# A change to a kernel

A Trainium2 kernel in Tile. Each change is traced through the code before it is run; then its result is given, and at the end why.

## The inputs

From the reference program:

~~~python
D_MODEL = 1024
BATCH = 1
SEQ = 1024
DEPTH = 1
DEC_BATCH = 8
DEC_SEQ = 1
PAST_LEN = 8192
PAGE_SIZE = 128
MIX_W = D_MODEL
POOL_W = MIX_W // 2
RWKV_W = MIX_W - POOL_W
POOL_WINDOWS = (2, 4, 8, 16)
N_POOL_GROUPS = len(POOL_WINDOWS)
POOL_GC = POOL_W // N_POOL_GROUPS
POOL_BUF = max(POOL_WINDOWS) - 1
HEAD_DIM = 64
N_HEADS = RWKV_W // HEAD_DIM
W_LORA = 64
A_LORA = 64
G_LORA = 128
SHIFT_W = 3 * RWKV_W + W_LORA + A_LORA + G_LORA
IN_W = POOL_W + SHIFT_W
D_FF = 4 * D_MODEL
RMS_EPS = 1e-6
GN_EPS = 64e-5
NORM_EPS = 1e-12
kernel_name = 'hymba_pool_rwkv7_decode_step'
_first_inputs = setup_inputs
_narrow_inputs = setup_inputs
~~~

The reference program's inputs, by name, type and shape:

~~~text
x_prompt: float32 [1, 1024, 1024]
x_sample: float32 [8, 1, 1024]
state_wkv: float32 [1, 8, 8, 64, 64]
state_shift: float32 [1, 8, 1, 1792]
state_pool: float32 [1, 8, 15, 512]
norm1_g: float32 [1, 1024]
w_in: float32 [1, 1024, 2304]
shift_mu: float32 [1, 1792]
pool_w: float32 [1, 4, 128, 128]
pool_scale: float32 [1, 512]
w0: float32 [1, 512]
w_lora_up: float32 [1, 64, 512]
a0: float32 [1, 512]
a_lora_up: float32 [1, 64, 512]
g_lora_up: float32 [1, 128, 512]
k_k: float32 [1, 512]
k_a: float32 [1, 512]
r_k: float32 [1, 8, 64]
ln_x_g: float32 [1, 512]
ln_x_b: float32 [1, 512]
w_out: float32 [1, 1024, 1024]
norm2_g: float32 [1, 1024]
w_up: float32 [1, 1024, 4096]
w_down: float32 [1, 4096, 1024]
norm_f_g: float32 [1024]
~~~

## The kernel

This version passes the check below. Parts that the changes do not touch are left out, as marked.

~~~python
from contextlib import ExitStack
import numpy as np
import concourse.bass as bass
from concourse import mybir
F32 = mybir.dt.float32
F32R = mybir.dt.float32r
AF = mybir.ActivationFunctionType
ALU = mybir.AluOpType
AX = mybir.AxisListType
PSUM = bass.MemoryType.PSUM
DRAM = bass.MemoryType.DRAM
P = 128
D = 1024
NP = 1024
NDEC = 8
T = NP + NDEC
BLK = [(0, 512), (512, 260), (772, 260)]
SEG = [(0, 256), (256, 256), (512, 256), (768, 264)]
HALF = [(0, 512), (512, 520)]
KT = D // P
NJ = 14
BIG = 1.0e38
LEAD = 600
LEADX = 300
LEADS = 1000
LEADW = 0
LEADE = 200
LEADI = 500
LEADJ = 500
NMA = 4
NRKV = 2
NWR = 4
NWH = 6
NX = 2
QUEUE = 1
ORDER = """R0 S0 R1 S1 I0 Q R2 C0 I1 R3 P00 P01 P02 T C1 S2 L S3 I2 R4 C2 I3 P10 R5 C3 S4 S5 I4 R6 C4 I5 R7 C5 S6 S7 I6 P11 C6 I7 P12 D"""
NBV = 4
NSEG = 4
V_G1, V_MU, V_PS, V_A0, V_KK, V_KA, V_RK, V_LG, V_LB, V_G2, V_GF, V_W0 = 0, 8, 22, 26, 30, 34, 38, 42, 46, 50, 58, 66
NVEC = 70
C_ID, C_MS, C_BO, C_CJ, C_ON, C_D = 0, 128, 256, 384, 512, 640
C_RC = C_D + 520
NCONST = C_RC + 64
def shape_constants():
    c = np.zeros((P, NCONST), np.float32)
    p = np.arange(P)
    s = p % 64
    c[:, C_ID:C_ID + 128] = np.eye(P)
    t = np.arange(64)
    c[:, C_MS:C_MS + 64] = s[:, None] < t[None, :]
    c[:, C_MS + 64:C_MS + 128] = s[:, None] <= t[None, :]
    same = (p[:, None] // 64) == (p[None, :] // 64)
    c[:, C_BO:C_BO + 128] = same
    c[:, C_CJ:C_CJ + 128] = np.eye(P) - same / 64.0
    c[:, C_ON:C_ON + 128] = 1.0
    c[:, C_D:C_D + 520] = np.arange(520) % 65 > 0
    for g, w in enumerate((2, 4, 8, 16)):
        c[:, C_RC + 16 * g:C_RC + 16 * g + 16] = 1.0 / np.minimum(w, np.arange(16) + 1)
    return c
class Unit:
    def __init__(self, hp, half):
        self.hp, self.half = hp, half
        self.nm = f"{hp}_{half}"
class Block:
    def __init__(self, n):
        self.q, self.b = n // 2 % 2, n % 2 + 2 * (n // 4)
        self.nm = f"{self.q}_{self.b}"
        self.U, self.AR, self.RB, self.BKT = {}, {}, {}, {}
def build(nc, tc, I, O, dbg=None):
    with ExitStack() as ctx:
        _build(ctx, nc, tc, I, O, dbg or {})
def _build(ctx, nc, tc, I, O, dbg):
    V, A, PE, SY, GP = nc.vector, nc.scalar, nc.tensor, nc.sync, nc.gpsimd
    def f32(ap):
        return ap.bitcast(F32)
    def act(out, in_, func=AF.Copy, bias=0.0, scale=1.0, **k):
        A.activation(out, in_, func, bias=bias, scale=scale, **k)
    def open_pool(stack, name, bufs=1, **k):
        return stack.enter_context(tc.tile_pool(name=name, bufs=bufs, **k))
    R = (slice(0, 64), slice(64, 128))
    QM = (A, GP, SY)[QUEUE]
    A.preload_act_table_set("natural_log_exp_and_others")
    cp = open_pool(ctx, "const")
    wp = open_pool(ctx, "weights")
    ps_d = open_pool(ctx, "psd", 2, space=PSUM)
    ps_m = open_pool(ctx, "psm", 2, space=PSUM)
    dr = open_pool(ctx, "scratch", space=DRAM)
    mix_d = [[dr.tile([P, HALF[i][1]], F32, name=f"mix{k}_{i}") for i in range(2)] for k in range(KT)]
    cst = cp.tile([P, NCONST], F32, name="cst")
    vec = cp.tile([P, NVEC], F32, name="vec")
    SY.dma_start(vec, I["vecs"])
    ident = cst[:, C_ID:C_ID + 128]
    MS = cst[:, C_MS:C_MS + 128]
    BO = cst[:, C_BO:C_BO + 128]
    CJ = cst[:, C_CJ:C_CJ + 128]
    ON = cst[:, C_ON:C_ON + 128]
    DM = cst[:, C_D:C_D + 520]
    col = lambda base, i: vec[:, base + i:base + i + 1]
    sm = cp.tile([P, 4], F32, name="sm")
    for i, v in enumerate((1e-6, 1e-12, 64e-5, -0.5)):
        V.memset(sm[:, i:i + 1], v)
    EPS6, EPS12, EPSG, MHALF = (sm[:, i:i + 1] for i in range(4))
    ona = cp.tile([P, 26], F32, name="ona")
    omu, oka, na0, nw0 = ona[:, 0:14], ona[:, 14:18], ona[:, 18:22], ona[:, 22:26]
    V.tensor_scalar(omu, vec[:, V_MU:V_MU + 14], -1.0, 1.0, ALU.mult, ALU.add)
    V.tensor_scalar(oka, vec[:, V_KA:V_KA + 4], -1.0, 1.0, ALU.mult, ALU.add)
    V.tensor_scalar(nw0, vec[:, V_W0:V_W0 + 4], -1.0, None, ALU.mult)
    V.tensor_scalar(na0, vec[:, V_A0:V_A0 + 4], -1.0, None, ALU.mult)
    def rstd(out, ps, ms, tmp):
        act(ms, ps, AF.Identity, bias=EPS6, scale=1.0 / D)
        act(tmp, ms, AF.Ln)
        act(out, tmp, AF.Exp, scale=-0.5)
        V.tensor_tensor(tmp, out, out, op=ALU.mult)
        V.scalar_tensor_tensor(tmp, tmp, -0.5, ms, ALU.mult, ALU.mult)
        V.scalar_tensor_tensor(out, tmp, 1.5, out, ALU.add, ALU.mult)
    def sigm(out, in_, bias, scale, last_bias=0.0):
        act(out, in_, AF.Exp, bias=bias, scale=scale)
        V.tensor_scalar(out, out, BIG, None, ALU.min)
        act(out, out, AF.Ln, bias=1.0)
        act(out, out, AF.Exp, scale=-1.0, bias=last_bias)
    def weights(src, into=None):
        out = []
        n = int(np.prod(src.shape[1:]))
        for o in range(0, n, 512):
            w = min(512, n - o)
            raw = wp.tile([P, 512], F32, tag="wr", name="wr", bufs=NWR)
            if len(src.shape) > 2:
                GP.dma_start(raw.rearrange("p (m c) -> p m c", c=P), src)
            else:
                GP.dma_start(raw[:, :w], src[:, o:o + w])
            if into:
                h, l = into
            else:
                h = wp.tile([P, 512], F32R, tag="wh", name="wh", bufs=NWH)
                l = wp.tile([P, 512], F32R, tag="wl", name="wl", bufs=NWH)
            with tc.high_priority(offset=LEADW):
                act(h[:, :w], raw[:, :w])
                V.tensor_tensor(l[:, :w], raw[:, :w], f32(h[:, :w]), op=ALU.subtract)
            out += [(h[:, c:c + P], l[:, c:c + P]) for c in range(0, w, P)]
        return out
    def gemm(ps, w, ops):
        n = 3 * len(ops)
        i = 0
        for (h, l), (mh, ml) in zip(w, ops):
            for lhs, rhs in ((h, mh), (h, ml), (l, mh)):
                PE.matmul(ps, lhs, rhs, start=i == 0, stop=i == n - 1)
                i += 1
    st_left, st_x, st_s = ExitStack(), ExitStack(), ExitStack()
    zp = open_pool(st_left, "zp", reuse_waits="tile")
    rcp = open_pool(st_left, "rcp", reuse_waits="tile")
    ps_c = open_pool(st_left, "psc", 1, space=PSUM)
    pcs = ps_c.tile([P, 512], F32, name="pcs")
    ps_i = open_pool(st_left, "psi", 1, space=PSUM)
    ps_y = open_pool(st_left, "psy", 2, space=PSUM)
    s1 = open_pool(st_s, "s1", reuse_waits="tile")
    pp = open_pool(st_x, "pp", side="right", reuse_waits="tile")
    xp = open_pool(st_x, "xp", side="right", reuse_waits="tile")
    big = lambda nm, t="u0": pp.tile([P, 536], F32, tag="p" + t, name=nm)
    X = {}
    def token_block(b):
        c0, n = SEG[b]
        xh = xp.tile([P, KT, 266], F32R, tag="xh", name=f"xh{b}", bufs=NX)
        xl = xp.tile([P, KT, 266], F32R, tag="xl", name=f"xl{b}", bufs=NX)
        rs = xp.tile([P, 266], F32, tag="rs", name=f"rs{b}", bufs=NX)
        X[b] = (xh, xl, rs)
        if b:
            for t, q in zip(X[b][:2], X[b - 1]):
                act(t[:, :, 0:2], f32(q[:, :, 256:258]))
        acc = big(f"acc{b}", "f" if b % 2 else "e")[:, :512].rearrange("p (k t) -> p k t", k=2)
        raw = []
        def parts(k):
            if b == 0:
                xr = big(f"xr{b}_{k}", ("u0", "u1", "d0", "d1")[k // 2])
            elif b == 1:
                xr = s1.tile([P, 512 if k > 2 else 520], F32, tag=("w", "a", "t", "kk")[k // 2], name=f"xr{b}_{k}")
            else:
                xr = wp.tile([P, 512], F32, tag="wr", name=f"xr{b}_{k}", bufs=NWR)
            xr = xr[:, :512].rearrange("p (k t) -> p k t", k=2)
            raw.append(xr)
            SY.dma_start(xr, I["xT"][:, k:k + 2, c0:c0 + 256])
            for i in range(2):
                x, g, h = xr[:, i, :], col(V_G1, k + i), xh[:, k + i, 2:258]
                act(h, x, scale=g)
                V.scalar_tensor_tensor(xl[:, k + i, 2:258], x, g, f32(h), ALU.mult, ALU.subtract)
        def square(k):
            xr = raw[k // 2]
            if k:
                act(xr, xr, AF.Square)
                V.tensor_tensor(acc, acc, xr, op=ALU.add)
            else:
                act(acc, xr, AF.Square)
        for k in range(0, KT, 2):
# ... lines 193 to 201 left out
        ss = (ps_i if b < 2 else ps_d).tile([P, 512], F32, tag="i" if b < 2 else "d", name=f"ss{b}")
        for i in range(2):
            PE.matmul(ss[:, :256], ON, acc[:, i, :], start=i == 0, stop=i == 1)
        if b == 3:
            xd, xg = (s1.tile([P, KT, NDEC], F32, tag=x, name=f"xd{x}") for x in ("t", "kk"))
            SY.dma_start(xd, I["xT"][:, :, NP:])
            V.tensor_tensor(xg, xd, vec[:, V_G1:V_G1 + 8].unsqueeze(2).to_broadcast([P, KT, NDEC]), op=ALU.mult)
            act(xh[:, :, 258:266], xg)
            V.tensor_tensor(xl[:, :, 258:266], xg, f32(xh[:, :, 258:266]), op=ALU.subtract)
            V.tensor_tensor(xg, xd, xd, op=ALU.mult)
            V.tensor_reduce(xd[:, 0, :], xg.rearrange("p k b -> p b k"), axis=AX.X, op=ALU.add)
            PE.matmul(ss[:, 256:264], ON, xd[:, 0, :], start=True, stop=True)
        ms, t = (s1.tile([P, 264], F32, tag="pr", name=f"{x}{b}", bufs=3) for x in ("ms", "tt"))
        with tc.high_priority(offset=LEADX if b == 2 else 0):
            rstd(rs[:, 2:n + 2], ss[:, :n], ms[:, :n], t[:, :n])
            if b:
                act(rs[:, 0:2], X[b - 1][2][:, 256:258])
        yield
    def project_block(m, w, b, use, o=2):
        n = SEG[b][1] + 2 - o
        first = m == 17 and b < 2
        ps = (ps_y if first else ps_d).tile([P, 512], F32, tag="y" if first else "d", name=f"pj{m}_{b}")
        gemm(ps[:, :n], w, [(X[b][0][:, k, o:o + n], X[b][1][:, k, o:o + n]) for k in range(KT)])
        with tc.high_priority(offset=LEADE):
            use(b, n, ps, X[b][2][:, o:])
    ahead, late = {}, {}
    def project_later():
        ws = [ahead.pop(m) for m in (16, 17)]
        for b in (2, 3):
            next(late.pop(b))
            if b == 2:
                next(late[3])
            for w, (m, use) in zip(ws, hold):
                project_block(m, w, b, use, 0)
    hold = []
    def project(m, half, use):
        if m > 15 and half:
            hold.append((m, use))
            return
        w = ahead.pop(m, None) or weights(I["w_in"][m])
        for b in (2 * half, 2 * half + 1):
            if b in late:
                with tc.high_priority(offset=LEADX):
                    next(late.pop(b))
            project_block(m, w, b, use, 0 if b else 2)
    tailU = zp.tile([P, 4, 23], F32, name="tailU")
    tailS = zp.tile([P, NJ, 9], F32, name="tailS")
    prevT = zp.tile([P, NJ, NDEC], F32, name="prevT")
    def shifted(j, half, out):
        mu = col(V_MU, j)
        def use(b, n, ps, rs):
            l0 = 256 * (b % 2)
            f = 0 if b else 2
            pr = s1.tile([P, 266], F32, tag="pr", name=f"pr{j}_{b}", bufs=3)
            V.tensor_tensor(pr[:, f:f + n], ps[:, :n], rs[:, :n], op=ALU.mult)
            act(out[:, l0:l0 + SEG[b][1]], pr[:, 2:f + n], scale=omu[:, j:j + 1])
            d = out[:, l0 + f // 2:l0 + 256]
            V.scalar_tensor_tensor(d, pr[:, 1 + f // 2:257], mu, d, ALU.mult, ALU.add)
            if b == 3:
                d = out[:, l0 + 256:l0 + 264]
                V.scalar_tensor_tensor(d, prevT[:, j, :], mu, d, ALU.mult, ALU.add)
                act(tailS[:, j, :], pr[:, 257:266])
        project(4 + j, half, use)
    wup, aup, lol = (zp.tile([P, 512], F32R, name=x) for x in ("wup", "aup", "lol"))
    glu = zp.tile([P, 512], F32, name="glu")
    Zt = {}
    def low_rank(half):
        n = HALF[half][1]
        z0 = big(f"z0{half}", "f")
        zw, za = (zp.tile([P, 520], F32R, tag=x, name=f"{x}{half}") for x in ("zw", "za"))
        z1 = zp.tile([P, 520], F32, tag="z1", name=f"z1{half}", bufs=2)
# ... lines 273 to 276 left out
        sigm(z0[0:64, :n], z0[0:64, :n], 0.0, 2.0)
        V.tensor_scalar(z0[0:64, :n], z0[0:64, :n], -2.0, 1.0, ALU.mult, ALU.add)
        for z, r, q in ((zw, R[0], R[1]), (za, R[1], R[0])):
            act(z[r, :n], z0[r, :n])
            V.tensor_tensor(z[q, :n], z0[r, :n], f32(z[r, :n]), op=ALU.subtract)
        sigm(z1[:, :n], z1[:, :n], 0.0, -1.0)
        Zt[half] = (zw, za, z1)
    def lora_up(ps, w, hp, z, r, cs):
        hcol = slice(hp * P, (hp + 1) * P)
        PE.matmul(ps, w[:, hcol], z[:, cs], start=True, stop=False)
        PE.matmul(ps, lol[r, hcol], z[r, cs], start=False, stop=True)
    dvec = zp.tile([P, 4, 5, NDEC], F32, name="dvec")
    rocol = zp.tile([P, 4, NDEC], F32, name="rocol")
    def rkv(U):
        U.k, U.r, U.v = (s1.tile([P, 520], F32, tag=x, name=f"{x}{U.nm}", bufs=NRKV) for x in "krv")
        for t, base in ((U.k, 4), (U.r, 0), (U.v, 8)):
            shifted(base + U.hp, U.half, t)
    Sf = [zp.tile([P, 2, 64], F32, name=f"Sf{q}") for q in range(2)]
    blocks = [Block(n) for n in range(8)]
    def stage1(U):
        hp, nm = U.hp, U.nm
        zw, za, _ = Zt[U.half]
        r3 = lambda x: x.rearrange("p (c t) -> p c t", t=64)
        tmp = lambda x, w=512: s1.tile([P, w], F32, tag=x, name=f"{x}{nm}")
        psm = lambda x: ps_m.tile([P, 512], F32, tag="m", name=f"{x}{nm}")
        k, r, v = U.k[:, :512], U.r[:, :512], U.v[:, :512]
        if U.half:
            for q, src in ((2, U.k), (3, U.r), (4, U.v)):
                act(dvec[:, hp, q, :], src[:, 512:520])
        pw = psm("pw")
        lora_up(pw, wup, hp, zw, R[0], slice(0, 512))
        w, a = tmp("w", 520), tmp("a", 520)
        w3 = w.rearrange("p (c t) -> p c t", t=65)
        V.memset(w3[:, :, 0:1], 0.0)
        sigm(w3[:, :, 1:65], r3(pw), nw0[:, hp:hp + 1], -1.0, MHALF)
        V.tensor_tensor_scan(w, DM, w, 0.0, ALU.mult, ALU.add)
        pa = psm("pa")
        lora_up(pa, aup, hp, za, R[1], slice(0, 512))
        sigm(a[:, :512], pa, na0[:, hp:hp + 1], -1.0)
        t, kk = tmp("t"), tmp("kk")
# ... lines 317 to 325 left out
        U.bv = rcp.tile([P, 512], F32, tag="bv", name=f"bv{nm}", bufs=NBV)
# ... lines 327 to 329 left out
        V.tensor_tensor(U.bv, pb, v, op=ALU.mult)
# ... lines 331 to 333 left out
        for i in range(2):
            cc, ls = slice(4 * i, 4 * i + 4), slice(256 * i, 256 * i + 256)
            nm = f"{hp}_{2 * U.half + i}"
            u, pair = hp % 2, hp // 2 + 2 * U.half
            B = blocks[2 * pair + i]
            B.U[u] = U
            if u == 0:
                B.AA = rcp.tile([P, 8 * 64 + 16], F32, tag="AA", name=f"AA{B.nm}", bufs=2)
                GP.memset(B.AA[:, 512:], 0.0)
                B.gam = rcp.tile([P, 2, 4], F32, tag="gam", name=f"gam{B.nm}", bufs=4)
            act(B.gam[:, u], Ep[:, cc, 64])
            A3 = B.AA[:, 256 * u:256 * u + 256].rearrange("p (c t) -> p c t", t=64)
            seg = u + 2 * i if pair % 2 else 2 * u + i
            AR, RB, BKT = B.AR[u], B.RB[u], B.BKT[u] = ARs[seg], RBs[seg], BKTs[seg]
            for h in range(2):
# ... lines 349 to 353 left out
            scs = [ps_m.tile([P, 4, 128], F32, tag="m", name=f"sc{nm}_{h}") for h in range(2)]
# ... lines 355 to 365 left out
            pt = ps_m.tile([P, 4, 128], F32, tag="m", name=f"bkt{nm}")
# ... lines 367 to 369 left out
        if u:
            for i in range(2):
                token_rows(blocks[2 * pair + i])
    def token_rows(B):
        i = B.b % 2
        B.SV = rcp.tile([P, 4, 2, 2, 64], F32, tag="SV", name=f"SV{B.nm}", bufs=2)
        S2 = B.SV.rearrange("p (c e) u h t -> p c e u h t", e=2)
        pv = ps_m.tile([P, 2, 2, 128], F32, tag="m", name=f"vt{B.nm}")
        for u in range(2):
            for c in range(2):
                PE.transpose(pv[:, c, u, :], B.U[u].v[:, 256 * i + 128 * c:256 * i + 128 * c + 128], ident)
        for h in range(2):
            for e in range(2):
                act(S2[R[1 - h], :, e, :, h, :], pv[R[e], :, :, 64 * h:64 * h + 64])
    ARs = [rcp.tile([P, 4, 2, 2, 64], F32, name=f"AR{i}") for i in range(NSEG)]
    RBs = [rcp.tile([P, 4, 2, 64], F32, name=f"RB{i}") for i in range(NSEG)]
    BKTs = [rcp.tile([P, 4, 2, 64], F32, name=f"BKT{i}") for i in range(NSEG)]
    BK = rcp.tile([P, 4, 2, 64], F32, name="BK")
    for t in ARs:
        for h in range(2):
            GP.memset(t[R[1 - h], :, 1, h, :], 0.0)
    Xs = rcp.tile([64, 272], F32, name="Xs")
    Es = rcp.tile([64, 16, 32], F32, name="Es")
    TTs = [rcp.tile([P, 8, 2, 64], F32, name=f"TT{i}") for i in range(2)]
    blk_d = [dr.tile([32 * 2080], F32, name=f"blk{i}") for i in range(2)]
    inv_d = [dr.tile([8, 4, 32, 64], F32, name=f"inv{i}") for i in range(2)]
    parity = [0]
    def inverse_setup():
        V.memset(Xs, 0.0)
        for t in range(16):
            V.memset(Xs[:, 17 * t:17 * t + 1], 1.0)
        V.memset(Es, 0.0)
        for t in TTs:
            V.memset(t, 0.0)
        for d in inv_d:
            for x in (d[:, :, 16:32, 0:32], d[:, :, 16:32, 32:64], d[:, :, 0:16, 16:48]):
                SY.dma_start(x.rearrange("c g i k -> (c g) i k"), Es[0:32])
    def inverse(B):
# ... lines 408 to 410 left out
        AA = B.AA[:, 0:512].rearrange("p (c t) -> p c t", t=64)
        Dg = rcp.tile([64, 272], F32, tag="Dg", name=f"Dg{B.nm}")
        tm = rcp.tile([64, 512], F32, tag="tm", name=f"tm{B.nm}")
        tw = rcp.tile([64, 64], F32, tag="tw", name=f"tw{B.nm}")
# ... lines 415 to 420 left out
        with tc.high_priority(offset=LEADI):
            m = 1
            while m < 16:
                nb = 8 // m
                def quarter(x, r, c):
                    o = 16 * m * r + m * c
                    x = x.rearrange("p (b q) -> p b q", b=nb)[:, :, o:o + 16 * m]
                    return x.rearrange("p b (i c) -> p b i c", c=16)[:, :, :, 0:m]
# ... lines 429 to 431 left out
                else:
                    W = tw[:, :8 * m].rearrange("p (b i j) -> p b i j", b=nb, i=m)
# ... lines 434 to 449 left out
            X = Xs[:, 0:256].rearrange("p (t s) -> p t s", s=16)
            XT = X.rearrange("p t s -> p s t")
# ... lines 452 to 456 left out
            SY.dma_start(fl(inv[:, :, 16:32, 16:32]), Es[32:64, :, 0:16])
            SY.dma_start(fl(inv[:, :, 0:16, 48:64]), Es[32:64, :, 0:16])
            TX = rcp.tile([P, 8, 64], F32, tag="TX", name=f"TX{B.nm}")
            SY.dma_start(TX, inv.rearrange("c g r k -> (g r) c k"))
        with tc.high_priority(offset=LEADJ):
            pi = ps_i.tile([P, 512], F32, tag="i", name=f"pi{B.nm}")
# ... lines 463 to 469 left out
            Z = rcp.tile([P, 8, 16], F32, tag="Z", name=f"Z{B.nm}")
            act(Z, pz)
            for c in range(8):
                for g in range(4):
                    r = slice(32 * g, 32 * g + 16)
                    PE.matmul(pv[r, c, :], Z[r, c, :], TX[r, c, 48:64], start=True, stop=True)
            for g in range(4):
                r = slice(32 * g, 32 * g + 16)
                act(TX[r, :, 16:32], pv[r])
            XB = rcp.tile([P, 8, 32], F32, tag="Dg", name=f"XB{B.nm}")
            V.transpose(XB, TX[:, :, 0:32])
            Z2 = rcp.tile([P, 8, 32], F32, tag="tm", name=f"Z2{B.nm}")
            RQ = [(slice(64 * h, 64 * h + 32), slice(64 * h + 32, 64 * h + 64)) for h in range(2)]
# ... lines 483 to 496 left out
    def chain(B):
        i, half = B.b % 2, B.b // 2
        SV, TT, Sq = B.SV, B.TT, Sf[B.q]
        for h in range(2):
            if B.b == 0:
                GP.memset(SV[R[h], 0, :, h, :], 0.0)
            else:
                act(SV[R[h], 0, :, h, :], Sq[R[h]])
        pyp = [ps_y.tile([P, 512], F32, tag="y", name=f"py{B.nm}_{u}") for u in range(2)]
        py = [x.rearrange("p (c h t) -> p c h t", h=2, t=64) for x in pyp]
        pq, pa = (pcs[:, o:o + 256].rearrange("p (u h t) -> p u h t", u=2, t=64) for o in (0, 256))
        pu = pa
        for c in range(4):
            gn = f"{B.nm}_{c}"
            gam = [B.gam[:, u, c:c + 1] for u in range(2)]
            sg = rcp.tile([P, 2, 2, 64], F32, tag="sg", name=f"sg{gn}", bufs=2)
# ... lines 513 to 515 left out
            Q = rcp.tile([P, 2, 2, 64], F32, tag="Q", name=f"Q{gn}", bufs=1)
# ... lines 517 to 527 left out
            for h in range(2):
                for u in range(2):
                    dst = Sq[R[h], u, :] if c == 3 else SV[R[h], c + 1, u, h, :]
                    V.scalar_tensor_tensor(dst, pu[R[h], u, h, :], gam[u][R[h]], sg[R[h], u, h, :], ALU.mult, ALU.add)
        ys, q = (rcp.tile([P, 2, 256], F32, tag=x, name=f"{x}{B.nm}") for x in ("ys", "q"))
        for u in range(2):
# ... lines 534 to 542 left out
        V.tensor_tensor(fl(ys), pm, fl(q), op=ALU.mult)
        ts = slice(256 * i, 256 * i + 256)
        for u in range(2):
            hp = 2 * B.q + u
            PE.matmul(pm[:, 256 * u:256 * u + 256], glu[:, hp * P:(hp + 1) * P], Zt[half][2][:, ts], start=True, stop=True)
        for u in range(2):
            hp = 2 * B.q + u
            out = ys[:, u]
            V.scalar_tensor_tensor(out, out, col(V_LG, hp), B.U[u].bv[:, ts], ALU.mult, ALU.add)
            V.scalar_tensor_tensor(out, out, col(V_LB, hp), pm[:, 256 * u:256 * u + 256], ALU.add, ALU.mult)
            QM.dma_start(mix_d[4 + hp][half][:, ts], out)
            if B.b == 3:
                QM.dma_start(O["wkv_p"][hp], Sq[:, u, :])
    def decode(dp):
# ... lines 557 to 560 left out
        da, dq, dk, dw, dy = (dp.tile([P, 4, 8], F32, tag=x, name=x) for x in ("da", "dq", "dk", "dw", "dy"))
        r2 = dp.tile([P, 4, 8, 2], F32, tag="r2", name="r2")
        i2 = dp.tile([P, 64], F32, tag="i2", name="i2")
        kk, b1, k, r, v = (dvec[:, :, q, :] for q in range(5))
        fl = lambda x: x.rearrange("p g b -> p (g b)")
        V.tensor_tensor(i2, ident[:, 0:64], ident[:, 64:128], op=ALU.add)
        V.memset(r2, 0.0)
        S = []
        for hp in range(4):
            S.append(dp.tile([P, 8, 64], F32, tag="S", name=f"dS{hp}", bufs=2))
            SY.dma_start(S[hp], I["state_wkvT"][:, hp])
        pt, pw = (ps_m.tile([P, 512], F32, tag="m", name=x) for x in ("pad", "pwd"))
        o4 = lambda c: pt[:, c:c + 32].rearrange("p (g b) -> p g b", b=8)
        for hp in range(4):
            lora_up(pt[:, 8 * hp:8 * hp + 8], aup, hp, za, R[1], slice(512, 520))
        for hp in range(4):
            lora_up(pw[:, 8 * hp:8 * hp + 8], wup, hp, zw, R[0], slice(512, 520))
        V.tensor_tensor(da, o4(0), v4(V_A0), op=ALU.add)
        sigm(da, da, 0.0, -1.0)
        V.tensor_tensor(dw, pw[:, 0:32].rearrange("p (g b) -> p g b", b=8), v4(V_W0), op=ALU.add)
        sigm(dw, dw, 0.0, -1.0, MHALF)
        act(dw, dw, AF.Exp, scale=-1.0)
        V.tensor_tensor(dk, k, v4(V_KK), op=ALU.mult)
        V.tensor_tensor(dq, dk, dk, op=ALU.mult)
# ... lines 585 to 587 left out
        V.tensor_tensor(kk, dk, dq, op=ALU.mult)
        V.tensor_tensor(b1, kk, da, op=ALU.mult)
        V.tensor_tensor(da, da, v4(V_KA), op=ALU.mult)
        V.tensor_tensor(da, da, bc4(oka), op=ALU.add)
        V.tensor_tensor(k, k, da, op=ALU.mult)
        V.tensor_tensor(dq, r, k, op=ALU.mult)
        V.tensor_tensor(dq, dq, v4(V_RK), op=ALU.mult)
        PE.matmul(pt[:, 128:160], BO, fl(dq), start=True, stop=True)
        V.tensor_tensor(rocol, o4(128), v, op=ALU.mult)
# ... lines 597 to 599 left out
        for hp in range(4):
            q5 = lambda q: dvec[:, hp, q, :]
            W, X2, T2 = (dp.tile([P, 8, 64], F32, tag=x, name=f"{x}{hp}") for x in ("dW", "dX", "dT"))
            pa, pv = (ps_m.tile([P, 512], F32, tag="m", name=f"{x}{hp}") for x in ("dpa", "dpv"))
# ... lines 604 to 612 left out
            V.tensor_tensor(T2, p3(pa), bc(q5(1)), op=ALU.mult)
            V.tensor_tensor(S[hp], S[hp], T2, op=ALU.subtract)
            V.tensor_tensor(W, p3(pv), bc(q5(2)), op=ALU.mult)
            V.tensor_tensor(S[hp], S[hp], W, op=ALU.add)
            for b in range(8):
                PE.matmul(pa[0:64, 2 * b:2 * b + 2], S[hp][:, b, :], r2[:, hp, b, :], start=True, stop=True)
            for h in range(2):
                act(dy[R[h], hp, :], pa[0:64, 0:16].rearrange("p (b h) -> p b h", h=2)[:, :, h])
            SY.dma_start(O["wkv_s"][:, hp], S[hp])
            yield
        pt = ps_m.tile([P, 512], F32, tag="m", name="ydT")
# ... lines 624 to 631 left out
        V.tensor_tensor(da, o4(64), dq, op=ALU.mult)
        V.tensor_tensor(da, da, v4(V_LG), op=ALU.mult)
        V.tensor_tensor(da, da, rocol, op=ALU.add)
        V.tensor_tensor(da, da, v4(V_LB), op=ALU.add)
        V.tensor_tensor(da, da, o4(192), op=ALU.mult)
        for hp in range(4):
            SY.dma_start(mix_d[4 + hp][1][:, 512:520], da[:, hp, :])
    poold = zp.tile([P, 4, NDEC], F32, name="poold")
    ucar = zp.tile([P, 4, 16], F32, name="ucar")
    def pool_rows():
        sp = big("sp")
        SY.dma_start(sp[:, :480], I["state_poolT"])
        for g, win in enumerate((2, 4, 8, 16)):
            V.tensor_reduce(poold[:, g, :], sp[:, 120 * g:120 * g + 120].rearrange("p (b r) -> p b r", r=15)[:, :, 16 - win:15],
                            axis=AX.X, op=ALU.add)
        QM.dma_start(O["pool_s"], I["state_pool"][:, 1:15, :])
    def pool_group(g, half):
        win = 2 << g
        u, d = big(f"u{g}_{half}", f"u{g % 2}"), big(f"d{g}_{half}", f"d{g % 2}")
        e = d if g == 0 else big(f"e{g}_{half}", "e")
        if half:
            act(u[:, 0:16], ucar[:, g, :])
        else:
            GP.memset(u[:, 0:16], 0.0)
        def use(b, n, ps, rs):
            l0 = 16 + 256 * (b % 2)
            V.tensor_tensor(u[:, l0:l0 + n], ps[:, :n], rs[:, :n], op=ALU.mult)
        w = weights(I["w_in"][g])
        for i in range(2):
            project_block(g, w, 2 * half + i, use)
            yield
        n = HALF[half][1]
        pw_sb = pp.tile([P, P], F32, tag="pw", name=f"pw{g}_{half}")
        GP.dma_start(pw_sb, I["pool_w"][g])
        if half:
            act(tailU[:, g, :], u[:, 16 + 497:16 + 520])
        else:
            act(ucar[:, g, :], u[:, 512:528])
        src, w, i, o = u, 1, g % 2, 1
        while w < win:
            dst = (d, e)[i]
            V.tensor_tensor(dst[:, o:528], src[:, o:528], src[:, o - w:528 - w], op=ALU.add)
            src, w, i = dst, 2 * w, 1 - i
            o += w
        c = 16
        if half:
            V.tensor_tensor(poold[:, g, :], poold[:, g, :], u[:, 528:536], op=ALU.add)
            V.scalar_tensor_tensor(d[:, 528:536], poold[:, g, :], 1.0 / win, u[:, 528:536], ALU.mult, ALU.subtract)
        else:
            V.tensor_tensor(d[:, 16:32], d[:, 16:32], cst[:, C_RC + 16 * g:C_RC + 16 * g + 16], op=ALU.mult)
            V.tensor_tensor(d[:, 16:32], d[:, 16:32], u[:, 16:32], op=ALU.subtract)
            c = 32
        V.scalar_tensor_tensor(d[:, c:528], d[:, c:528], 1.0 / win, u[:, c:528], ALU.mult, ALU.subtract)
        yield
        for o, w in ((0, 256), (256, n - 256)):
            ps = ps_m.tile([P, 512], F32, tag="m", name=f"po{g}_{half}_{o}")
            PE.matmul(ps[:, :w], pw_sb, d[:, 16 + o:16 + o + w], start=True, stop=True)
            act(d[:, 16 + o:16 + o + w], ps[:, :w], scale=col(V_PS, g))
        QM.dma_start(mix_d[g][half], d[:, 16:16 + n])
    groups = {}
    def pools(half, part):
        if part == 0:
            groups[half] = [pool_group(g, half) for g in range(4)]
        for g in ((0, 1, 0, 1, 0, 1), (2, 3, 2, 3, 0, 1, 2, 3), (2, 3))[part]:
            next(groups[half][g], None)
    def tails():
        QM.dma_start(O["tailU"], tailU)
        QM.dma_start(O["tailS"], tailS)
    units = [Unit(n % 4, n // 4) for n in range(8)]
    starts = [token_block(b) for b in range(2)]
    ahead[16] = weights(I["w_in"][16, :, 0:512])
    next(starts[0])
    ahead[16] += weights(I["w_in"][16, :, 512:])
    for t in starts:
        next(t)
    ahead[17] = weights(I["w_in"][17])
    SY.dma_start(cst, I["consts"])
    for t in starts:
        next(t)
    SY.dma_start(prevT, I["state_shiftT"])
    for w, r, src in ((wup, R[0], "w_lora_up"), (aup, R[1], "a_lora_up")):
        raw = wp.tile([P, 512], F32, tag="wr", name=f"r{src}", bufs=NWR)
        for q in R:
            SY.dma_start(raw[q], I[src])
        act(w, raw)
        V.tensor_tensor(lol[r], raw[r], f32(w[r]), op=ALU.subtract)
    SY.dma_start(glu, I["g_lora_up"])
    inverse_setup()
    low_rank(0)
    def lead_chain(B):
        with tc.high_priority(offset=LEAD):
            chain(B)
    def later_tokens():
        with tc.high_priority(offset=LEADX):
            late.update((b, token_block(b)) for b in (2, 3))
            next(late[2])
            ahead[16] = weights(I["w_in"][16])
            ahead[17] = weights(I["w_in"][17])
    st_d = ExitStack()
    dec = []
    def decode_start():
        st_s.close()
        dec.append(decode(open_pool(st_d, "dp", reuse_waits="tile")))
        next(dec[0])
    calls = {"R": (rkv, units), "S": (stage1, units), "I": (inverse, blocks), "C": (lead_chain, blocks)}
    for c in ORDER.split():
        if c[0] in calls:
            call, of = calls[c[0]]
            call(of[int(c[1])])
        elif c[0] == "P":
            pools(int(c[1]), int(c[2]))
        else:
            {"Q": pool_rows, "T": later_tokens, "L": lambda: low_rank(1), "D": decode_start}[c]()
    dec = dec[0]
    tails()
    st_x.close()
    x1 = []
    def open_x1(half):
        n = HALF[half][1]
        xq = open_pool(ctx, f"x1{half}", side="right", reuse_waits="tile")
        x1.append(xq.tile([P, KT, n], F32, name=f"x1{half}"))
    def load_x1(half):
        c0, n = HALF[half]
        for k in range(0, KT, 4):
            SY.dma_start(x1[half][:, k:k + 4, :], I["xT"][:, k:k + 4, c0:c0 + n])
    def x1s(m, c, n):
        h = int(c >= 512)
        return x1[h][:, m, c - 512 * h:c - 512 * h + n]
    def mixed(op, k, half, bufs):
        n = HALF[half][1]
        raw = op.tile([P, n], F32, tag="mr", name=f"mr{k}_{half}", bufs=bufs)
        h = op.tile([P, n], F32R, tag="mh", name=f"mh{k}_{half}", bufs=8)
        l = op.tile([P, n], F32R, tag="ml", name=f"ml{k}_{half}", bufs=8)
        SY.dma_start(raw, mix_d[k][half])
        act(h, raw)
        V.tensor_tensor(l, raw, f32(h), op=ALU.subtract)
        return h, l
    def out_block(m, w, ops, half, o, q):
        c = HALF[half][0] + o
        ps = ps_d.tile([P, 512], F32, tag="d", name=f"mx{half}_{m}_{o}_{len(ops)}")
        gemm(ps[:, :q], w, [(h[:, o:o + q], l[:, o:o + q]) for h, l in ops])
        d = x1s(m, c, q)
        V.tensor_tensor(d, ps[:, :q], d, op=ALU.add)
    lead_chain(blocks[7])
    open_x1(0)
    with tc.tile_pool(name="opa", bufs=1, side="right", reuse_waits="tile") as op:
        ops = [mixed(op, k, 0, NMA) for k in range(KT)]
        load_x1(0)
        for m in range(KT):
            out_block(m, weights(I["w_out"][m]), ops, 0, 0, 512)
            next(dec, None)
    open_x1(1)
    for _ in dec:
        pass
    st_d.close()
    st_left.close()
    hq = open_pool(ctx, "h2", reuse_waits="tile")
    h2 = [hq.tile([P, KT, T], F32R, tag=f"h2{x}", name=f"h2{x}") for x in "hl"]
    rs2 = hq.tile([P, T], F32, name="rs2")
    def square_sum(ps, m, c, n, acc, sq):
        act(sq if m else acc, x1s(m, c, n), AF.Square)
        if m:
            V.tensor_tensor(acc, acc, sq, op=ALU.add)
        if m == KT - 1:
            PE.matmul(ps[:, :n], ON, acc, start=True, stop=True)
    def norm2(c, n, tmp):
        for m in range(KT):
            x, h, g = x1s(m, c, n), h2[0][:, m, c:c + n], col(V_G2, m)
            act(h, x, scale=g)
            V.scalar_tensor_tensor(h2[1][:, m, c:c + n], x, g, f32(h), ALU.mult, ALU.subtract)
        ss = ps_m.tile([P, 512], F32, tag="m", name=f"ss2{c}")
        acc = tmp(f"acc2{c}")[:, :n]
        for m in range(KT):
            square_sum(ss, m, c, n, acc, m and tmp(f"sq2_{c}_{m}")[:, :n])
        rstd(rs2[:, c:c + n], ss[:, :n], tmp(f"ms2{c}")[:, :n], tmp(f"tt2{c}")[:, :n])
    ups = {}
    def up(f, w, b):
        if f not in ups:
            ups[f] = [mp.tile([P, T], F32R, tag=f"u{x}", name=f"u{x}{f}", bufs=6) for x in "hl"]
        uh, ul = ups[f]
        c, n = BLK[b]
        cs = slice(c, c + n)
        ps = ps_u.tile([P, 512], F32, tag="u", name=f"up{f}_{c}")
        gemm(ps[:, :n], w, [(h2[0][:, k, cs], h2[1][:, k, cs]) for k in range(KT)])
        u = tmp(f"u{f}_{c}")[:, :n]
        V.scalar_tensor_tensor(u, ps[:, :n], 0.0, rs2[:, cs], ALU.max, ALU.mult)
        V.tensor_tensor(u, u, u, op=ALU.mult)
        act(uh[:, cs], u)
        V.tensor_tensor(ul[:, cs], u, f32(uh[:, cs]), op=ALU.subtract)
    ps_u = open_pool(ctx, "psu", 4, space=PSUM)
    with tc.tile_pool(name="opb", bufs=1, reuse_waits="tile") as op:
        ops = [mixed(op, k, 1, 3) for k in range(KT - 1)]
        load_x1(1)
        for m in range(KT):
            w = weights(I["w_out"][m, :, :(KT - 1) * P])
            for o in (0, 260):
                out_block(m, w, ops, 1, o, 260)
        norm2(0, 512, lambda x: op.tile([P, 512], F32, tag="n2", name=x, bufs=2))
        last = [mixed(op, KT - 1, 1, 3)]
        w7 = [w for m in (0, 4) for w in weights(I["w_out"][m:m + 4, :, (KT - 1) * P:].rearrange("m p c -> p m c"))]
        for m in range(KT):
            for o in (0, 260):
                out_block(m, w7[m:m + 1], last, 1, o, 260)
    mp = open_pool(ctx, "mlp", reuse_waits="tile")
    tmp = lambda x, t="u": mp.tile([P, 512], F32, tag=t, name=x, bufs=3 if t == "u" else 1)
    w = weights(I["w_up"][0])
    up(0, w, 0)
    for c, n in BLK[1:]:
        norm2(c, n, tmp)
    for b in (1, 2):
        up(0, w, b)
    def ups_of(f):
        w = weights(I["w_up"][f])
        for b in range(3):
            up(f, w, b)
    def down(g, m, b, w):
        c, n = BLK[b]
        ps = ps_d.tile([P, 512], F32, tag="d", name=f"dn{g}_{m}_{b}")
        gemm(ps[:, :n], w, [(ups[4 * g + j][0][:, c:c + n], ups[4 * g + j][1][:, c:c + n]) for j in range(4)])
        d = x1s(m, c, n)
        V.tensor_tensor(d, ps[:, :n], d, op=ALU.add)
    for f in range(1, 4):
        ups_of(f)
    for g in range(7):
        ups_of(4 * g + 4)
        for m in range(KT):
            w = weights(I["w_down"][g, m])
            for b in range(3):
                down(g, m, b, w)
        for f in range(4 * g + 5, 4 * g + 8):
            ups_of(f)
    w7 = [hq.tile([P, 8, 512], F32R, tag=f"h2{x}", name=f"w7{x}") for x in "hl"]
    ws = [weights(I["w_down"][7, m], None if m < 4 else [x[:, m, :] for x in w7]) for m in range(KT)]
    pending = []
    def final(b, m, rs):
        c, n = BLK[b]
        h = int(b > 0)
        d = x1s(m, c, n)
        V.scalar_tensor_tensor(d, d, col(V_GF, m), rs, ALU.mult, ALU.mult)
        k = 2 if b == 2 else 4
        if m % k == k - 1:
            o = c - 512 * h
            (A if m == 3 else SY).dma_start(O["yT"][:, m + 1 - k:m + 1, c:c + n], x1[h][:, m + 1 - k:m + 1, o:o + n])
    for b, (c, n) in enumerate(BLK):
        ss = ps_u.tile([P, 512], F32, tag="u", name=f"ss3{b}")
        acc = tmp(f"acc3{c}", "acc")[:, :n]
        for m in range(KT):
            down(7, m, b, ws[m])
            d = x1s(m, c, n)
            sq = tmp(f"sq3_{b}_{m}")[:, :n] if m else acc
            act(sq, d, AF.Square)
            if 0 < m < KT - 1:
                V.tensor_tensor(acc, acc, sq, op=ALU.add)
            if m > KT - 3:
                PE.matmul(ss[:, :n], ON, acc if m < KT - 1 else sq, start=m < KT - 1, stop=m == KT - 1)
            if pending and (b == 2 or m > 2):
                final(*pending.pop(0))
# ... lines 889 to 892 left out
        rs = mp.tile([P, 512], F32, tag="rs3", name=f"rs3{b}", bufs=2)[:, :n]
# ... lines 894 to 897 left out
OUTS = {
# ... lines 899 to 901 left out
def layout(inp):
    g = lambda n: np.asarray(inp[n])
    cols = lambda n: g(n).reshape(-1, P).T
    tiles = lambda w: w.reshape(w.shape[0] // P, P, -1, P).transpose(2, 1, 0, 3)
    A = {}
    x = np.concatenate([g("x_prompt")[0], g("x_sample")[:, 0]])
    A["xT"] = x.T.reshape(KT, P, T).transpose(1, 0, 2)
    A["consts"] = shape_constants()
    A["vecs"] = np.concatenate([cols(n) for n in ("norm1_g", "shift_mu", "pool_scale", "a0", "k_k", "k_a", "r_k",
                                                  "ln_x_g", "ln_x_b", "norm2_g", "norm_f_g", "w0")], axis=1)
    A["w_in"] = tiles(g("w_in")[0]).reshape(18, P, D)
    A["w_out"] = tiles(g("w_out")[0]).reshape(8, P, D)
    A["w_up"] = tiles(g("w_up")[0]).reshape(32, P, D)
    A["w_down"] = g("w_down")[0].reshape(8, 4, P, 8, P).transpose(0, 3, 2, 1, 4).reshape(8, 8, P, 512)
# ... lines 916 to 924 left out
def program(A, dbg=()):
    import concourse.bacc as bacc
    import concourse.tile as tile
    nc = bacc.Bacc("TRN2", target_bir_lowering=False, num_devices=1)
    I = {n: nc.dram_tensor(f"in_{n}", a.shape, F32, kind="ExternalInput").ap() for n, a in A.items()}
    O = {n: nc.dram_tensor(f"out_{n}", s, F32, kind="ExternalOutput").ap() for n, s in OUTS.items()}
    G = {n: nc.dram_tensor(f"dbg_{n}", s, F32, kind="ExternalOutput").ap() for n, s in dbg}
    with tile.TileContext(nc) as tc:
        build(nc, tc, I, O, G)
    return nc
def kernel(**inputs):
    from concourse.bass_utils import run_bass_kernel_spmd as run
    A = layout(inputs)
    nc = program(A)
    r = run(nc, [{f"in_{n}": a for n, a in A.items()}], core_ids=[0]).results[0]
    return outputs({n: r[f"out_{n}"] for n in OUTS})
def outputs(o):
    y = o["yT"].transpose(2, 1, 0).reshape(T, D)
    rows = lambda t: t.transpose(2, 1, 0).reshape(t.shape[2], -1)
    shift, pool = rows(o["tailS"]), rows(o["tailU"])
    return (
        y[:NP].reshape(1, NP, D), y[NP:].reshape(NDEC, 1, D),
        o["wkv_p"].reshape(1, 1, 8, 64, 64).transpose(0, 1, 2, 4, 3),
        shift[0].reshape(1, 1, 1, NJ * P), pool[:15].reshape(1, 1, 15, 512),
        o["wkv_s"].reshape(2, 64, 4, NDEC, 64).transpose(3, 2, 0, 4, 1).reshape(1, NDEC, 8, 64, 64), shift[1:].reshape(1, 8, 1, NJ * P),
        np.concatenate([o["pool_s"], pool[15:, None]], axis=1)[None],
    )
~~~

## The check

Each version is built for the chip and then run in the instruction-level simulator with its race detector on. The run must end, and the outputs must be finite and agree with the reference within bounds. A version can fail by a data race, a semaphore race, a deadlock, NaN or inf, wrong values, a read of memory that it has not written, or a refusal by the build. The simulator fills memory that was never written with NaN and refuses most reads of bytes that still belong to an earlier tile. Tile gives a tile its slot at its first write; tiles of one tag take their slots in the order in which the code first writes them, while other ready work may be reordered; a deadlock over slots is found when the kernel is built.

## Change 1, to the kernel above

~~~diff
--- before.py
+++ after.py
@@ -33,7 +33,7 @@
 NWH = 6
 NX = 2
 QUEUE = 1
-ORDER = """R0 S0 R1 S1 I0 Q R2 C0 I1 R3 P00 P01 P02 T C1 S2 L S3 I2 R4 C2 I3 P10 R5 C3 S4 S5 I4 R6 C4 I5 R7 C5 S6 S7 I6 P11 C6 I7 P12 D"""
+ORDER = """R0 S0 R1 S1 I0 Q R2 C0 I1 R3 P00 P01 P02 T C1 S2 L S3 I2 R4 C2 I3 P10 R5 C3 S4 S5 I4 R6 P11 C4 I5 R7 P12 C5 S6 S7 M0 I6 D M1 C6 I7 M2 M3 C7"""
 NBV = 4
 NSEG = 4
 V_G1, V_MU, V_PS, V_A0, V_KK, V_KA, V_RK, V_LG, V_LB, V_G2, V_GF, V_W0 = 0, 8, 22, 26, 30, 34, 38, 42, 46, 50, 58, 66
@@ -125,7 +125,7 @@
             w = min(512, n - o)
             raw = wp.tile([P, 512], F32, tag="wr", name="wr", bufs=NWR)
             if len(src.shape) > 2:
-                GP.dma_start(raw.rearrange("p (m c) -> p m c", c=P), src)
+                GP.dma_start(raw.rearrange("p (m c) -> p m c", c=src.shape[-1]), src)
             else:
                 GP.dma_start(raw[:, :w], src[:, o:o + w])
             if into:
@@ -729,6 +729,43 @@
             ahead[17] = weights(I["w_in"][17])
     st_d = ExitStack()
     dec = []
+    x1_d = [dr.tile([P, KT, n], F32, name=f"x1_{i}") for i, (_, n) in enumerate(HALF)]
+    mx = {}
+    def mixed_early(half):
+        mx[half] = []
+        n = HALF[half][1]
+        for k in range(KT - 2 * half):
+            if k % 4 == 0:
+                h, l = (xp.tile([P, KT, 266], F32R, tag=x, name=f"m{x}{k}_{half}", bufs=NX).rearrange("p k t -> p (k t)")
+                        for x in ("xh", "xl"))
+            c = slice(n * (k % 4), n * (k % 4) + n)
+            raw = big(f"mr{k}_{half}", ("f", "e", "u0", "u1")[k % 4])[:, :n]
+            SY.dma_start(raw, mix_d[k][half])
+            act(h[:, c], raw)
+            V.tensor_tensor(l[:, c], raw, f32(h[:, c]), op=ALU.subtract)
+            mx[half].append((h[:, c], l[:, c]))
+    def out_early(m, half):
+        c0, n = HALF[half]
+        ops = mx[half]
+        x = big(f"xm{m}_{half}", f"d{m % 2}")[:, :n]
+        SY.dma_start(x, I["xT"][:, m, c0:c0 + n])
+        w = weights(I["w_out"][m, :, :len(ops) * P])
+        for o, q in ((0, 260), (260, 260)) if half else ((0, 512),):
+            ps = ps_d.tile([P, 512], F32, tag="d", name=f"mx{half}_{m}_{o}")
+            gemm(ps[:, :q], w, [(h[:, o:o + q], l[:, o:o + q]) for h, l in ops])
+            V.tensor_tensor(x[:, o:o + q], ps[:, :q], x[:, o:o + q], op=ALU.add)
+        SY.dma_start(x1_d[half][:, m, :], x)
+    def outs(part):
+        half, part = part // 2, part % 2
+        if part == 0:
+            if half:
+                for _ in dec[0]:
+                    pass
+            mixed_early(half)
+        for m in range(4 * part, 4 * part + 4):
+            out_early(m, half)
+            if dec:
+                next(dec[0], None)
     def decode_start():
         st_s.close()
         dec.append(decode(open_pool(st_d, "dp", reuse_waits="tile")))
@@ -738,6 +775,8 @@
         if c[0] in calls:
             call, of = calls[c[0]]
             call(of[int(c[1])])
+        elif c[0] == "M":
+            outs(int(c[1]))
         elif c[0] == "P":
             pools(int(c[1]), int(c[2]))
         else:
@@ -751,9 +790,8 @@
         xq = open_pool(ctx, f"x1{half}", side="right", reuse_waits="tile")
         x1.append(xq.tile([P, KT, n], F32, name=f"x1{half}"))
     def load_x1(half):
-        c0, n = HALF[half]
         for k in range(0, KT, 4):
-            SY.dma_start(x1[half][:, k:k + 4, :], I["xT"][:, k:k + 4, c0:c0 + n])
+            SY.dma_start(x1[half][:, k:k + 4, :], x1_d[half][:, k:k + 4, :])
     def x1s(m, c, n):
         h = int(c >= 512)
         return x1[h][:, m, c - 512 * h:c - 512 * h + n]
@@ -772,15 +810,9 @@
         gemm(ps[:, :q], w, [(h[:, o:o + q], l[:, o:o + q]) for h, l in ops])
         d = x1s(m, c, q)
         V.tensor_tensor(d, ps[:, :q], d, op=ALU.add)
-    lead_chain(blocks[7])
-    open_x1(0)
-    with tc.tile_pool(name="opa", bufs=1, side="right", reuse_waits="tile") as op:
-        ops = [mixed(op, k, 0, NMA) for k in range(KT)]
-        load_x1(0)
-        for m in range(KT):
-            out_block(m, weights(I["w_out"][m]), ops, 0, 0, 512)
-            next(dec, None)
-    open_x1(1)
+    for half in range(2):
+        open_x1(half)
+        load_x1(half)
     for _ in dec:
         pass
     st_d.close()
@@ -820,18 +852,13 @@
         V.tensor_tensor(ul[:, cs], u, f32(uh[:, cs]), op=ALU.subtract)
     ps_u = open_pool(ctx, "psu", 4, space=PSUM)
     with tc.tile_pool(name="opb", bufs=1, reuse_waits="tile") as op:
-        ops = [mixed(op, k, 1, 3) for k in range(KT - 1)]
-        load_x1(1)
-        for m in range(KT):
-            w = weights(I["w_out"][m, :, :(KT - 1) * P])
-            for o in (0, 260):
-                out_block(m, w, ops, 1, o, 260)
         norm2(0, 512, lambda x: op.tile([P, 512], F32, tag="n2", name=x, bufs=2))
-        last = [mixed(op, KT - 1, 1, 3)]
-        w7 = [w for m in (0, 4) for w in weights(I["w_out"][m:m + 4, :, (KT - 1) * P:].rearrange("m p c -> p m c"))]
-        for m in range(KT):
-            for o in (0, 260):
-                out_block(m, w7[m:m + 1], last, 1, o, 260)
+        ops = [mixed(op, k, 1, 3) for k in range(KT - 2, KT)]
+        for m in range(0, KT, 2):
+            w = weights(I["w_out"][m:m + 2, :, (KT - 2) * P:].rearrange("m p c -> p m c"))
+            for i in range(2):
+                for o in (0, 260):
+                    out_block(m + i, w[2 * i:2 * i + 2], ops, 1, o, 260)
     mp = open_pool(ctx, "mlp", reuse_waits="tile")
     tmp = lambda x, t="u": mp.tile([P, 512], F32, tag=t, name=x, bufs=3 if t == "u" else 1)
     w = weights(I["w_up"][0])
~~~

### Trace

1. Hunks in order.
 - `ORDER`: P11 and P12 move ahead of C4 and C5; D moves between I6 and C6; M0..M3 and C7 are added.
 - `weights`: the 3-D view uses `c=src.shape[-1]`.
 - New DRAM tiles `x1_0`, `x1_1`; new `mixed_early` (tags xh, xl, pf, pe, pu0, pu1), `out_early` (pd0, pd1, wr/wh/wl, PSUM tag d) and `outs`; dispatch for "M".
 - `load_x1` reads `x1_d`. The `opa` pool and the late C7 are removed; both x1 pools open in one loop.
 - `opb`: `norm2(0, ...)` comes first, then only k = 6, 7 of half 1.

2. ORDER and the recurrence. `self.q, self.b = n // 2 % 2, n % 2 + 2 * (n // 4)` gives blocks 0..3 half 0 and 4..7 half 1; blocks 4, 5 have q=0 and 6, 7 have q=1. The new relative order of R, S, I, C is ... I4 R6 C4 I5 R7 C5 S6 S7 I6 C6 I7 C7, as before. Is an AR segment overwritten while still needed? S4/S5 (pair 2) give block 4 segments 0, 2 and block 5 segments 1, 3. S6 writes 0 and 2, S7 writes 1 and 3, after C4 and C5 in the code. The order is kept, so the dependences through AR, RB, BKT, SV and AA are too.

3. Pool groups moved earlier. Each generator has three yields and an end. P10 steps groups 0 and 1 three times. P11 runs 2,3,2,3,0,1,2,3. Its first step gives u2 the slot `pu0`; group 0's last read of u is the `scalar_tensor_tensor` before its third yield, already issued. d2 is first written in the third step of group 2, after group 0 ended. Weights live across yields are two groups of two wh tiles, 4 of `NWH = 6`. P12 ends groups 2 and 3, so `mix_d[0..3][1]` is written by `QM.dma_start(mix_d[g][half], ...)` before M2, and all `pp` tiles are finished before M0.

4. D before C6. `st_s.close()` ends pool s1. Does later code still touch s1? R, S, L and the token blocks are the users printed; all are past, and `token_rows`, which reads `B.U[u].v`, is called inside stage1. The printed chain reads `B.U[u].bv`, from `rcp`. The printed inverse uses rcp, ps_i and DRAM. Lines 408-410, 415-420, 429-431, 434-449, 452-456, 463-469, 483-496, 513-515, 517-527 and 534-542 are left out and are not guessed at. Decode needs dvec from S4..S7 and rkv of half 1, all issued. Pools dp, zp, rcp, pp and xp were already open together at the old D, so no new space sum arises.

5. Decode stepping. D takes the first step. M0 runs with `dec == []`, so `if dec:` skips. M1 steps it four times with `next(dec[0], None)`; counting printed yields, that is hp 1, 2, 3 and the end. M2 drains whatever remains before `mixed_early(1)`. Could a decode PSUM tile stay live across a yield and starve tag m (2 slots)? pa and pv are made anew after each yield and their last printed reads are before it, for instance `act(dy[...], pa[...])`. Nothing printed of that tag spans a yield. After the loop, `dec = dec[0]` names the generator that M2 has already drained, so the later drain is a no-op, and `outs` is not called again.

6. `mixed_early(0)`, k=0..7. k=0 and k=4 take new xh/xl tiles of 8*266 = 2128 columns; 4*512 = 2048 fit. With `NX` 2 their slots are X[2] and X[3]'s. Are those done? Every half-1 projection (R4..R7, P10..P12) and L precedes M0 in the code, so the tile dependences release them. raw uses pf, pe, pu0, pu1; k=4 reuses pf after k=0's `act` and subtract. Width is at most 520 of 536. Sources: `mix_d[0..3][0]` come from P00..P02; `mix_d[4..7][0]` from C0..C3, both 256-column halves. All are written.

7. `mixed_early(1)`, k=0..5. 4*520 = 2080 of 2128 columns fit. The two new tile pairs wait for the readers of half 0's pairs, which are the M0 and M1 gemms, all earlier in code. Sources: `mix_d[4..5][1]` columns 0..511 come from C4 and C5, and 512..519 from decode's `SY.dma_start(mix_d[4 + hp][1][:, 512:520], ...)`, drained just before. So the SY load cannot meet unwritten bytes; the DRAM tile accesses are ordered by tracked dependences, not queue order.

8. `out_early`. Half 0: q=512 fp32 is one bank, within the 512-column limit the Trainium skill's PSUM page states. Half 1: 260+260 = 520 columns. `weights(I["w_out"][m, :, :len(ops) * P])` returns 8 entries, or 6 from chunks of 512 and 256; the layout stores column k*128+c, so entry k matches op k. `tensor_tensor` has one PSUM input and one SBUF input, legal for VectorE. x in pd0/pd1 is loaded, added and stored; m=2 reuses pd0 after m=0's store. Each m writes `x1_d[half][:, m, :]` in full, m=0..7.

9. Slots under priority. Could `lead_chain` at offset 600 wedge against M tiles? First writes of one tag follow code order, and run serially no tag above needs more than its slots: d 2, wh 6, xh 2. The earliest unissued instruction can therefore always proceed once its predecessors complete. This closes the deadlock question for the printed tags.

10. x1 pools. `open_x1(0)`, `open_x1(1)` follow `st_x.close()`; the left side still has zp, rcp and dp, as it did at the old `open_x1(1)`. `load_x1` reads `x1_d` slices k..k+3, all written in step 8. mx handles are not read after st_x closes.

11. `opb`. `norm2(0, 512)` needs x1[0] complete: half 0 summed all eight k in M0/M1. `x1[1]` holds k=0..5 plus the residual. For k = 6, 7, C6 and C7 plus decode wrote `mix_d[6..7][1]`. The weight view is [P, 2, 256], n=512, c=256; entries are (m,6),(m,7),(m+1,6),(m+1,7), and `w[2 * i:2 * i + 2]` pairs with ops [6, 7]. Each k is added once: 6 + 2 = 8. `norm2` on columns 512.. runs later, in `mp`. Names `mr6_1`, `mr7_1` do not repeat the early ones, and PSUM names differ by the `_2` suffix.

12. Weighing. No printed line yields a fault. The riskiest new access is M2's read of `mix_d[4..5][1]`, whose last eight columns come from decode; `for _ in dec[0]: pass` ahead of `mixed_early(half)` closes it. What remains is left-out lines of chain, decode and inverse touching s1 or holding a PSUM tile. The forecast is a pass.

Verdict before the run: it passes the check (chance of passing: 83 in 100).

### Result

The version passed the check. It also gave the right result on a Trainium2 chip.

## Why change 1 passed

A near version produced NaN or inf:

~~~text
NonfiniteError: mix4_1_79 has 1024 nan elements, 1.5384615384615385%
~~~

From that version to this one:

~~~diff
--- before.py
+++ after.py
@@ -759,4 +759,7 @@
         half, part = part // 2, part % 2
         if part == 0:
+            if half:
+                for _ in dec[0]:
+                    pass
             mixed_early(half)
         for m in range(4 * part, 4 * part + 4):
~~~

The easiest place to break is M2's early load `SY.dma_start(raw, mix_d[k][half])` for k = 4 and 5 in half 1. Two writers fill those DRAM tiles. C4 and C5 write columns 0 to 511; decode writes the last eight, `SY.dma_start(mix_d[4 + hp][1][:, 512:520], da[:, hp, :])`, only after its last yield.

`for _ in dec[0]: pass` ahead of `mixed_early(half)` puts those writes earlier in the code than the load, so Tile's tracked dependence can order them.

The near version differs only by lacking these lines. Its message counts 1024 NaN in mix4_1, 1.538%: the tile holds 128 × 520 = 66560 elements, and 128 × 8 = 1024 is exactly decode's columns. The simulator fills unwritten memory with NaN, so the load met bytes no instruction had yet written. Tiles 0 to 3 come whole from the pool groups, which fits mix4_1 being the one named.

The rule comes from the code and the check: every byte that a load reads from a tile must be written, in code order, before the load. In the kernel before the change, the drain of `dec` stood before the half-1 `mixed` calls in `opb`.

The trace in hindsight. The forecast was right. Step 7 decided it, with step 5 giving the drain. Step 5's count, "hp 1, 2, 3 and the end", was limited to printed yields: four are printed, and D's step plus M1's four would finish decode. The message shows decode unfinished at M2, so a left-out line likely holds at least one more yield; the drain made the count immaterial. Steps 4, 5 and 9 rested partly on left-out lines of chain, inverse and decode. The pass settles their doubts about pool s1, PSUM slots and deadlock for this build; the chip run confirms its right result.

To carry over. When a read of a tile filled by a generator moves earlier, check that the generator is run past the write of the bytes read, here to its end, before the first reading line.
